# A change to a kernel

A Trainium2 kernel in raw Bass. Each change is traced through the code before it is run; then its result is given, and at the end why.

## The inputs

From the reference program:

~~~python
D_MODEL = 1024
BATCH = 1
SEQ = 256
DEPTH = 2
DEC_BATCH = 8
DEC_SEQ = 4
PAST_LEN = 2048
PAGE_SIZE = 128
N_A_LAYERS = (DEPTH + 1) // 2
N_B_LAYERS = DEPTH // 2
N_VRES = max(N_B_LAYERS - 1, 0)
CHUNK = 128
A_WIDTH = 2 * D_MODEL
A_GROUPS = 8
A_GROUP_DIM = A_WIDTH // A_GROUPS
HEAD_DIM = 64
N_HEADS = D_MODEL // HEAD_DIM
LORA_W = 64
LORA_A = 64
LORA_V = 32
LORA_G = 160
D_FF = 2816
N_EXPERTS = 8
TOP_K = 2
RMS_EPS = 1e-6
LN_EPS = 1e-5
GN_EPS = 64e-5
kernel_name = "gmlp_chunk_rwkv7_hybrid_step"
~~~

The reference program's inputs, by name, type and shape:

~~~text
x_prompt: float32 [1, 256, 1024]
x_sample: float32 [8, 4, 1024]
state_shift: float32 [1, 8, 1024]
state_wkv: float32 [1, 8, 16, 64, 64]
norm_mix_g: float32 [2, 1024]
norm_ffn_g: float32 [2, 1024]
norm_out_g: float32 [1024]
a_w_in: float32 [1, 1024, 4096]
a_b_in: float32 [1, 4096]
a_ln_g: float32 [1, 2048]
a_ln_b: float32 [1, 2048]
a_w_s: float32 [1, 8, 128, 128]
a_b_s: float32 [1, 8, 128]
a_w_out: float32 [1, 2048, 1024]
b_mu: float32 [1, 6, 1024]
b_w_rkv: float32 [1, 3, 1024, 1024]
b_w0: float32 [1, 1024]
b_w1: float32 [1, 1024, 64]
b_w2: float32 [1, 64, 1024]
b_a0: float32 [1, 1024]
b_a1: float32 [1, 1024, 64]
b_a2: float32 [1, 64, 1024]
b_v0: float32 [0, 1024]
b_v1: float32 [0, 1024, 32]
b_v2: float32 [0, 32, 1024]
b_g1: float32 [1, 1024, 160]
b_g2: float32 [1, 160, 1024]
b_k_k: float32 [1, 1024]
b_k_a: float32 [1, 1024]
b_r_k: float32 [1, 16, 64]
b_lnx_g: float32 [1, 1024]
b_lnx_b: float32 [1, 1024]
b_w_out: float32 [1, 1024, 1024]
f_w_gate: float32 [1, 1024, 2816]
f_w_up: float32 [1, 1024, 2816]
f_w_down: float32 [1, 2816, 1024]
m_router: float32 [1, 1024, 8]
m_w_gate: float32 [1, 8, 1024, 2816]
m_w_up: float32 [1, 8, 1024, 2816]
m_w_down: float32 [1, 8, 2816, 1024]
~~~

## The kernel

This version passes the check below. Parts that the changes do not touch are left out, as marked.

~~~python
from contextlib import ExitStack
import concourse.bass as bass
from concourse import mybir
ALU = mybir.AluOpType
ACT = mybir.ActivationFunctionType
AX_X = mybir.AxisListType.X
F32 = mybir.dt.float32
F32R = mybir.dt.float32r
I32 = mybir.dt.int32
U32 = mybir.dt.uint32
P = 128
D, DC = 1024, 8
NP_, NB, NS = 256, 8, 4
SMP = NB * NS
T = NP_ + SMP
TILES = ((0, 128), (128, 128), (256, 32))
# ... lines 17 to 21 left out
E_, CAP = 8, 96
# ... lines 23 to 27 left out
RING = 4
# ... lines 29 to 34 left out
def trunk_kernel(nc, a, out):
    with ExitStack() as ctx:
        def sb(name, shape, dt=F32):
            return ctx.enter_context(nc.sbuf_tensor(name, shape, dt))
        def sem(name):
            return ctx.enter_context(nc.semaphore(name))
        banks = [ctx.enter_context(nc.psum_tensor(f"bank{i}", [P, 512], F32)) for i in range(8)]
        xT = sb("xT", [P, DC, T])
        vec = sb("vec", [P, 256])
# ... lines 44 to 46 left out
        ones = sb("ones", [P, P])
# ... lines 48 to 50 left out
        rinv = sb("rinv", [P, T])
        with nc.sbuf_tensor("arena", [P, ARENA], F32) as arena:
            pass
        with ExitStack() as ff:
            def sbf(name, shape, dt=F32R):
                return ff.enter_context(nc.sbuf_tensor(name, shape, dt))
# ... lines 57 to 63 left out
        with ExitStack() as first:
            def sba(name, shape, dt=F32R):
                return first.enter_context(nc.sbuf_tensor(name, shape, dt))
# ... lines 67 to 75 left out
        with ExitStack() as second:
            def sbb(name, shape, dt=F32R):
                return second.enter_context(nc.sbuf_tensor(name, shape, dt))
# ... lines 79 to 84 left out
        with ExitStack() as third:
            third.enter_context(nc.sbuf_tensor("skip_f", [P, 19712], F32))
# ... lines 87 to 90 left out
        with nc.sbuf_tensor("hrow", [P, 4, D], F32) as hrow:
            hrow = hrow[:, 1:4, :]
        hH, hL = [sb(name, [P, FC, CAP], F32R) for name in ("hH", "hL")]
        with nc.sbuf_tensor("ytk", [P, 3, 2, D], F32) as ytk:
# ... lines 95 to 106 left out
        Dh = nc.dram_tensor("token_rows", (T, D), F32, kind="Internal").ap()
# ... lines 108 to 115 left out
        B = [RING * SLOT + DC * T * k for k in range(10)]
        TOK = B[9] + DC * T
        CHN = TOK + 9 * D
# ... lines 119 to 121 left out
        col, at = {}, 0
# ... lines 123 to 167 left out
        X = view(B[0] + 2048, D, "p (h t) -> p h t", h=H)
# ... lines 169 to 183 left out
        mskS = view(CHN + 7424, 2 * SMP, "p (r t) -> p r t", parts=2 * SMP, r=2)
        bmask = view(CHN + 7552, NB, parts=2 * SMP)
        router = view(CHN + 7560, 64, "p (k e) -> p k e", k=DC)
# ... lines 187 to 191 left out
        KBx = view(B[8], 2048, "p (k x b j) -> p k x b j", parts=2 * SMP, k=2, x=2, b=NB)
        MSq = view(CHN + 3072, D, "p (h r t) -> p h r t", parts=2 * SMP, h=H, r=2)
        W1q = view(CHN + 4096, 512, parts=2 * SMP)
        Qs = view(CHN + 4608, 256, "p (q r t) -> p q r t", q=4, r=2)
        XTq, Xq, T1q = [view(B[0] + 4352 + 512 * k, 512, "p (h t) -> p h t", parts=2 * SMP, h=H) for k in range(3)]
        SB = slice(SMP, 2 * SMP)
        wkvo = view(CHN + 1024 + 4 * T, 512, "p (c j) -> p c j", c=DC)
        h3T = tokens(B[8])
        def eview(off, n, pattern=None, parts=P, **kw):
            return view(off, n, pattern, parts=parts, mem=emem, **kw)
        tri = eview(0, P)
        slots_i = eview(128, CAP)
        exp_i = eview(224, E_)
        rbase = 256
        def rt3(k, dt=F32):
            v_ = eview(rbase + 32 * k, 27, "p (i e) -> p i e", i=3)
            return v_ if dt is F32 else v_.bitcast(dt)
        logit, top, topi, topf = rt3(0), rt3(1), rt3(2, U32), rt3(3)
        oh1, gate, chosen, place, wts = rt3(4), rt3(5), rt3(6), rt3(7), rt3(8)
        most = eview(rbase + 300, 2)
        most_i = eview(rbase + 302, 1).bitcast(I32)
        tokid = eview(rbase + 304, 3)
        pk = eview(rbase + 308, 6, "p (i k) -> p i k", i=3)
        pk1, pk2, pk3 = [eview(rbase + 316 + 8 * k, 6, "p (i k) -> p i k", i=3) for k in range(3)]
        ci = eview(rbase + 340, 6, "p (i k) -> p i k", i=3).bitcast(I32)
        ixi = eview(rbase + 348, E_).bitcast(I32)
# ... lines 218 to 224 stand in the diff
        psel = eview(rbase + 368, 48, "p (i k e) -> p i k e", i=3, k=2)
        S = {}
        for name in """const pool_order vec_in x_in wsS_in vec_ready tr_ready xt_ready sq_ready
            norm_sum rms_ready rinv_ready h_ready f_hi f_lo f_xh f_xl bias_lo sq_sum gr_ready ws_tr ws_copied ws_masked z_ready gelu_done
            v_tr v_evac v_aggr std_ready v_rstd v_norm mix_ready mix_done ao_ready ffg_ready ffu_ready
            sg_ready hf_ready fd_ready masks end_tr end_rows shift_out xx_ready mx_ready
            lo1_ready lo1_done lo2_ready lo2_done kvr_ready kvr_done kk_raw kk_sq kn_ready kn_root kk_chain
# ... lines 232 to 234 left out
            gn_root gn_add g_ready yg_ready wo_ready r_const edge_rows r_logit r_chain r_exp r_e r_sel r_pos r_most xtk_dve
            h_tr h_act h_dve e_sx e_ix e_it e_rows e_xtr e_xga e_xgd e_piece e_hi e_lo e_sg e_he e_htr e_hh e_hl e_ya e_yd
            e_yout hrow_out c_chain c_idx c_in c_add o_next o_std chunkv_out y_out q_pe q_act q_dve q_pool exp_ready scaled r_done rows_in
# ... lines 238 to 283 left out
        for n, (loads, _, _) in enumerate(pieces):
# ... lines 285 to 304 left out
        def norm_square(k, sq, c):
            nc.scalar.wait_ge(S["xt_ready"], DC * k + c + 1)
            nc.scalar.activation(sq[:, c, :], xT[:, c, :], ACT.Square).then_inc(S["sq_ready"], 1)
        def norm_root(k):
            nc.scalar.wait_ge(S["norm_sum"], k)
            nc.scalar.activation(rt[:, :], banks[6][:, 0:T], ACT.Sqrt, bias=eps[:, 0:1],
                                 scale=1.0 / D).then_inc(S["rms_ready"], 1)
# ... lines 312 to 315 left out
        def norm_dve(k, gain, dst):
            nc.vector.wait_ge(S["rms_ready"], k)
            nc.vector.reciprocal(rinv[:, :], rt[:, :]).then_inc(S["rinv_ready"], 1)
            nc.vector.wait_ge(S["rinv_ready"], k)
            for c in range(DC):
                nc.vector.scalar_tensor_tensor(
                    out=dst[:, c, :], in0=xT[:, c, :], scalar=vec[:, gain + c:gain + c + 1],
                    in1=rinv[:, :], op0=ALU.mult, op1=ALU.mult).then_inc(S["h_ready"], 1)
# ... lines 324 to 411 left out
        def bc(ap, axis, shape):
            return ap.unsqueeze(axis).to_broadcast(shape)
        def vec_rows(eng, lo, hi):
            at = 0
            for name, n in VEC_ROWS:
# ... lines 417 to 422 left out
                if lo <= at < hi:
                    eng.dma_start(vecrows[at % P:at % P + n, at // P, :], flat).then_inc(S["vec2_in" if lo else "vec_in"], 16)
# ... lines 425 to 427 left out
        def _(sp):
            sp.dma_start(xtok[:, 0, :], a["x_prompt"][0, 0:128, :]).then_inc(landed[RING], 16)
            sp.dma_start(xtok[:, 1, :], a["x_prompt"][0, 128:256, :]).then_inc(landed[RING + 1], 16)
            sp.dma_start(xtok[0:SMP, 2, :], a["x_sample"].rearrange("b t d -> (b t) d")).then_inc(landed[RING + 2], 16)
            def stream(lo, hi):
                for n in range(lo, hi):
                    if n >= RING:
                        _, name, value = pieces[n - RING]
# ... lines 436 to 442 left out
            sp.dma_start(lnG, a["a_ln_g"].to_broadcast([P, AW])).then_inc(S["rows_in"], 16)
            sp.dma_start(lnB, a["a_ln_b"].to_broadcast([P, AW])).then_inc(S["rows_in"], 16)
            sp.dma_start(bsB[:, :, 0:P], a["a_b_s"].to_broadcast([P, G, P])).then_inc(S["rows_in"], 16)
            sp.dma_start(router, a["m_router"][0].rearrange("(k p) e -> p k e", p=P)).then_inc(S["rows_in"], 16)
            stream(RING + 2, 24)
            sp.wait_ge(S["v_norm"], 3)
            sp.dma_start(out["chunk_v"].rearrange("a b t n -> (a b t) n"), vtok[0:SMP, 2, :]).then_inc(S["chunkv_out"], 16)
# ... lines 450 to 478 left out
                sp.wait_ge(S["e_ya"], rd * E_ + (e + 1))
                sp.wait_ge(S["e_yd"], rd * E_ + (e + 1))
                sp.dma_start(Dy[CAP * e:CAP * e + CAP, :], yS[0:CAP, :]).then_inc(S["e_yout"], 16)
            def e_round(rd):
                for g in range(ALL):
                    if g > EPIECES and g % EPIECES == 12:
                        y_store(rd, g // EPIECES - 1)
# ... lines 486 to 495 stand in the diff
                sp.dma_start(dst, ytk[0:n, i, 0, :]).then_inc(S["y_out"], 16)
            e_round(0)
            sp.wait_ge(S["r_most"], 2)
            with sp.If(sp.value_load(most_i[0:1, 0:1], min_val=0, max_val=T) > CAP):
                with sp.Fori(0, 2) as ps:
                    e_round(ps + 1)
                for i in range(3):
                    sp.wait_ge(S["h_dve"], 3 + i + 1)
                    store(i)
            with sp.Else():
                for i in range(3):
                    sp.wait_ge(S["h_dve"], 3 + i + 1)
                    if i:
                        sp.wait_ge(S["h_act"], 6 + i)
# ... lines 510 to 516 left out
        def _(pool):
            g = nc.gpsimd
            count = [0]
            def step(ins):
                count[0] += 1
                ins.then_inc(S["pool_order"], 1)
# ... lines 523 to 526 left out
            g.memset(ones[:, :], 1.0).then_inc(S["const"], 1)
# ... lines 528 to 533 left out
            step(g.memset(wsS[0:SMP], 0.0))
# ... lines 535 to 588 left out
            g.tensor_tensor(wa_mu.rearrange("p k (i n) -> p k i n", i=2), wa.rearrange("p k (i n) -> p k i n", i=2),
                            bc(mu_wa, 3, [P, DC, 2, LW]), ALU.mult).then_inc(S["masks"], 1)
# ... lines 591 to 594 left out
            g.tensor_copy(XT, bc(id64, 1, [P, 2 * H, 64]).rearrange("p (i h) t -> p i h t", i=2)).then_inc(S["masks"], 1)
            pool.wait_ge(S["masks"], 3)
            g.tensor_copy(XTq[SB], bc(id64[SB, SMP:2 * SMP], 1, [SMP, H, SMP])).then_inc(S["masks"], 1)
            def key_blocks(p):
                kk = Kk[0:2 * SMP, 2, P * p:P * p + P].rearrange("p (x j) -> p x j", x=2)
                g.tensor_tensor(KBx[:, p % 2], bc(kk, 2, [2 * SMP, 2, NB, HD]),
                                bc(bmask.unsqueeze(1), 3, [2 * SMP, 2, NB, HD]), ALU.mult).then_inc(S["q_pool"], 1)
# ... lines 602 to 610 left out
            for st in steps:
                if st[0] == "q_qs":
                    p = st[1]
                    q_wait(pool, "q_qs", p)
                    g.tensor_tensor(S0[p], S0[p], bc(pc[:, p, 4:12], 2, [P, NB, HD]), ALU.mult) \
# ... lines 616 to 623 left out
            step(g.memset(tri, 1.0))
            step(g.affine_select(out=tri, in_=tri, compare_op=ALU.is_gt, fill=0.0, base=0,
                                 pattern=[[1, P]], channel_multiplier=-1))
            g.iota(slots_i, pattern=[[1, CAP]], base=0, channel_multiplier=0,
                   allow_small_or_imprecise_dtypes=True).then_inc(S["r_const"], 1)
            g.iota(exp_i, pattern=[[1, E_]], base=0, channel_multiplier=0,
                   allow_small_or_imprecise_dtypes=True).then_inc(S["r_const"], 1)
            g.memset(chosen, 0.0).then_inc(S["r_const"], 1)
            g.memset(place, 0.0).then_inc(S["r_const"], 1)
            for i in range(3):
                g.iota(tokid[:, i:i + 1], pattern=[[0, 1]], base=P * i, channel_multiplier=1,
# ... lines 635 to 640 stand in the diff
            pool.dma_start(outg[:, :], a["norm_out_g"].rearrange("(o n) -> o n", o=1).to_broadcast([P, D])) \
                .then_inc(S["edge_rows"], 16)
            for c in range(DC):
                pool.wait_ge(S["r_chain"], c + 1)
                g.tensor_tensor(yT[:, c, :], yT[:, c, :], bonT[:, c, :], ALU.add).then_inc(S["gn_add"], 1)
            norm_add(3, tokens(B[9]))
            pool.wait_ge(S["edge_rows"], 48)
            pool.wait_ge(S["hrow_out"], 48)
            def e_round(rd):
                for e in range(E_):
# ... lines 651 to 653 left out
                    g.indirect_dma_start(out=xrow[:, e % 2, :], out_offset=None, in_=Dh[:, :],
# ... lines 655 to 664 left out
                for i, (_, n) in enumerate(TILES):
# ... lines 666 to 675 left out
            pool.wait_ge(S["r_most"], 2)
# ... lines 677 to 681 left out
        def _(act):
# ... lines 683 to 685 left out
            for i, (_, n) in enumerate(TILES):
# ... lines 687 to 692 left out
                nc.scalar.activation(xstat[0:n, 1, i:i + 1], xstat[0:n, 0, i:i + 1], ACT.Sqrt, bias=eps[0:n, 0:1],
                                     scale=1.0 / D).then_inc(S["std_ready"], 1)
            nc.scalar.activation(rt[:, 1:2], eps[:, 0:1], ACT.Gelu)
            act.wait_ge(S["vec_ready"], 1)
# ... lines 697 to 758 left out
            for c in range(DC):
                if c + 3 < DC:
                    o_w_high(c + 3)
                act.wait_ge(S["xt_ready"], DC + c + 1)
# ... lines 763 to 802 left out
            for n in range(16):
# ... lines 804 to 810 left out
                if n == 12:
# ... lines 812 to 814 left out
                    s_.activation(kkT, kkT, ACT.Exp, scale=-0.5).then_inc(S["kn_root"], 1)
            act.wait_ge(S["scan_ready"], DC + 1)
            s_.activation(dT, dT, ACT.Exp, scale=-DECAY).then_inc(S["exp_ready"], 1)
            act.wait_ge(S["kk_chain"], DC + 2)
            s_.activation(kkT, t1T, ACT.Exp, scale=-DECAY).then_inc(S["exp_ready"], 1)
            act.wait_ge(S["exp_ready"], 2)
            s_.activation(t1T, t1T, ACT.Exp, scale=DECAY).then_inc(S["exp_ready"], 1)
# ... lines 822 to 827 left out
            for st in steps:
# ... lines 829 to 835 left out
                elif k == "t1":
                    _, i, m = st
# ... lines 838 to 896 left out
                elif k == "gv":
                    c = st[1]
                    act.wait_ge(S["gn_var"], c + 1)
                    s_.activation(rstd[:, c, :], banks[4 + c % 2][:, 0:T], ACT.Ln, bias=eps[:, 2:3], scale=1.0 / HD) \
# ... lines 901 to 904 left out
                elif k == "gx":
                    act.wait_ge(S["gn_root"], DC)
                    for c in range(DC):
                        s_.activation(rstd[:, c, :], rstd[:, c, :], ACT.Exp, scale=-0.5).then_inc(S["gn_root"], 1)
            act.wait_ge(S["q_out"], 16 * DC)
            act.wait_ge(S["st_out"], 16)
            norm_act(3, tokens(B[9]))
            for n in range(0, 6, 2):
                act.wait_ge(S["h_tr"], n + 1)
                i, q = n // 2, n % 2
# ... lines 915 to 923 stand in the diff
                    act.wait_ge(S["e_piece"], rd * ALL + (g - HRING + 1))
                s_.activation(wH[:, g % HRING, :], ering[:, g % MRING, :], ACT.Copy).then_inc(S["e_hi"], 1)
            def e_x_high(rd, e):
                for j in range(2):
                    act.wait_ge(S["e_xtr"], rd * 2 * E_ + (2 * e + j + 1))
                    s_.activation(xgH[:, 4 * j:4 * j + 4, CAP * (e % 2):CAP * (e % 2) + CAP],
                                  banks[2 + j][:, 0:4 * CAP].rearrange("p (c s) -> p c s", c=4),
# ... lines 931 to 936 left out
            for n in range(0, 6, 2):
# ... lines 938 to 940 left out
                s_.activation(xtk[0:rows, i, 512 * q:512 * q + 512], banks[4 + n % 4][0:rows, :], ACT.Copy) \
                    .then_inc(S["h_act"], 1)
# ... lines 943 to 993 left out
            with act.Else():
# ... lines 995 to 1012 left out
                for i in (1, 2):
                    n = TILES[i][1]
                    act.wait_ge(S["r_chain"], r_first + i + 1)
                    act.wait_ge(S["o_next"], 9 + i)
                    s_.activation(ytk[0:n, i, 0, 0:512], ytk[0:n, i, 0, 0:512], ACT.Copy, scale=ost[0:n, 2, i:i + 1]) \
                        .then_inc(S["h_act"], 1)
        @block.vector
        def _(dve):
# ... lines 1021 to 1039 left out
            v.tensor_copy(vec[:, 0:P], banks[7][:, 0:P]).then_inc(S["vec_ready"], 1)
# ... lines 1041 to 1043 left out
            def a_w_low(n):
# ... lines 1045 to 1047 left out
                v.tensor_tensor(low, raw, inW[n % 3].bitcast(F32), ALU.subtract).then_inc(S["f_lo"], 1)
            def o_w_low(c):
# ... lines 1050 to 1052 left out
                v.tensor_tensor(low, raw, outW[c % 3].bitcast(F32), ALU.subtract).then_inc(S["f_lo"], 1)
# ... lines 1054 to 1059 left out
            def v_scale(i):
                n = TILES[i][1]
                dve.wait_ge(S["rows_in"], 64)
                v.scalar_tensor_tensor(out=vtok[0:n, i, :], in0=vtok[0:n, i, :], scalar=lnmv[0:n, i, 0:1],
                                       in1=lnG[0:n, :], op0=ALU.subtract, op1=ALU.mult).then_inc(S["v_rstd"], 1)
# ... lines 1065 to 1067 left out
            def x_columns(c):
                dve.wait_ge(S["tr_ready"], DC + 3 + c)
                v.tensor_copy(xT[:, c, :], banks[4 + c % 2][:, 0:T]).then_inc(S["xt_ready"], 1)
            dve.wait_ge(S["vec_ready"], 1)
            a_w_low(0)
            for c in range(DC):
                dve.wait_ge(S["h_ready"], c + 1)
                v.scalar_tensor_tensor(out=inL[:, c, :], in0=banks[c][:, 0:T], scalar=vcol("norm_mix_g", c), in1=inH[:, c, :].bitcast(F32),
                                       op0=ALU.mult, op1=ALU.subtract).then_inc(S["f_xl"], 1)
            for n in range(1, 32):
                a_w_low(n)
                if n == 21:
# ... lines 1080 to 1084 left out
                    v.tensor_copy(vec[:, P:VEC_N], banks[7][:, 0:VEC_N - P]).then_inc(S["vec_ready"], 1)
                if n == 22:
                    dve.wait_ge(S["vec_ready"], 2)
# ... lines 1088 to 1090 left out
                if n == 9:
                    dve.wait_ge(S["rows_in"], 64)
                    v.tensor_scalar(bsB[:, :, P:2 * P], bsB[:, :, 0:P], 1.0 / P, None, ALU.mult).then_inc(S["v_rstd"], 1)
                    v.tensor_scalar(bsB[:, :, NP_:T].rearrange("p g (b s) -> p g b s", s=NS),
                                    bc(bsB[:, :, 0:NS], 2, [P, G, NB, NS]), 1.0 / P, None, ALU.mult).then_inc(S["v_rstd"], 1)
# ... lines 1096 to 1113 left out
            v.tensor_tensor(bsL[:, :, :], bsB, bsH[:, :, :].bitcast(F32), ALU.subtract).then_inc(S["bias_lo"], 1)
            o_w_low(0)
            dve.wait_ge(S["gelu_done"], 32)
            for c in range(AC + 1):
# ... lines 1118 to 1122 left out
                if c:
                    dve.wait_ge(S["f_xh"], c)
                    v.tensor_tensor(vL[:, c - 1, :], vP[:, c - 1, :], vH[:, c - 1, :].bitcast(F32), ALU.subtract).then_inc(S["f_xl"], 1)
            def f_w_low(n):
                dve.wait_ge(S["f_hi"], W_LO + n + 1)
                w = f_words(n)
                v.tensor_tensor(fw[n % FRING][1][:, 0:w], fring[:, (F_GU + n) % RING, 0:w],
                                fw[n % FRING][0][:, 0:w].bitcast(F32), ALU.subtract).then_inc(S["f_lo"], 1)
            def f_x_low(c):
                dve.wait_ge(S["f_xh"], X_HI + c + 1)
                v.scalar_tensor_tensor(out=fxL[:, c, :], in0=xT[:, c, :], scalar=vcol("norm_ffn_g", c),
                                       in1=fxH[:, c, :].bitcast(F32), op0=ALU.mult, op1=ALU.subtract).then_inc(S["f_xl"], 1)
            for c in range(DC):
# ... lines 1136 to 1140 left out
                v.tensor_tensor(xT[:, c, :], banks[c % 4][:, 0:T], xT[:, c, :], ALU.add).then_inc(S["xt_ready"], 1)
# ... lines 1142 to 1144 left out
            def f_down(c):
                dve.wait_ge(S["fd_ready"], 2 * c + 2)
                v.tensor_tensor(sgF[:, c % 4, :], banks[c % 4][:, 0:T], rinv[:, :], ALU.mult).then_inc(S["gr_ready"], 1)
                dve.wait_ge(S["gr_ready"], FC + c + 1)
                v.tensor_tensor(xT[:, c, :], sgF[:, c % 4, :], xT[:, c, :], ALU.add).then_inc(S["xt_ready"], 1)
            for n in range(FPIECES):
                if n == 1:
                    dve.wait_ge(S["rms_ready"], 1)
                    v.reciprocal(rinv[:, :], rt[:, :]).then_inc(S["rinv_ready"], 1)
                    dve.wait_ge(S["rinv_ready"], 1)
                if n % 2 == 1 and n < 22:
                    for j in range(2):
                        m = n - 1 + j
                        dve.wait_ge(S["ffg_ready"], m + 1)
                        v.tensor_tensor(sgF[:, m % 4, :], banks[j][:, 0:T], rinv[:, :], ALU.mult).then_inc(S["gr_ready"], 1)
# ... lines 1160 to 1185 left out
            v.tensor_tensor(xxT[:, :, 1:NP_], hT[:, :, 0:NP_ - 1], hT[:, :, 1:NP_], ALU.subtract).then_inc(S["xx_ready"], 1)
# ... lines 1187 to 1190 left out
            v.tensor_tensor(xs[:, :, :, 0], shift, hs[:, :, :, 0], ALU.subtract).then_inc(S["xx_ready"], 1)
# ... lines 1192 to 1215 left out
            v.tensor_tensor(dT, t1T, dT, ALU.subtract).then_inc(S["scan_ready"], 1)
# ... lines 1217 to 1224 left out
            def at_ends(src, dst, ends):
                for lo, hi, s0, n, w in ((0, NP_, 0, 4, CH), (NP_, T, 4, NB, NS)):
                    v.tensor_tensor(dst[:, :, lo:hi].rearrange("p c (n s) -> p c n s", n=n),
                                    src[:, :, lo:hi].rearrange("p c (n s) -> p c n s", n=n),
                                    bc(ends[:, :, s0:s0 + n], 3, [P, DC, n, w]), ALU.mult).then_inc(S["scaled"], 1)
# ... lines 1230 to 1260 left out
            def gn_scale(c):
                dve.wait_ge(S["gn_root"], DC + c + 1)
                v.scalar_tensor_tensor(out=yT[:, c, :], in0=yT[:, c, :], scalar=vcol("b_lnx_g", c), in1=rstd[:, c, :],
                                       op0=ALU.mult, op1=ALU.mult).then_inc(S["r_chain"], 1)
            for st in steps:
                k = st[0]
                if k == "score":
                    _, i, g_ = st
                    n, b0 = 4 * i + g_, 6 if i else 2 * (g_ % 3)
                    for h2 in range(2):
                        dve.wait_ge(S["sc_ready"], 2 * n + h2 + 1)
                        v.tensor_tensor(MS[:, :, i, 4 * g_ + h2:4 * g_ + 4:2, :].rearrange("p s h t -> p h s t"),
                                        banks[b0 + h2][:, :].rearrange("p (h s t) -> p h s t", h=2, s=4),
                                        bc(msk, 1, [P, 2, 4, 64]), ALU.mult).then_inc(S["ms_ready"], 1)
# ... lines 1275 to 1281 left out
                elif k == "xl":
                    _, i, m = st
# ... lines 1284 to 1312 left out
                elif k == "q_score":
                    g_ = st[1]
                    q_wait(dve, "q_score", g_)
                    for h2 in range(2):
                        v.tensor_tensor(MSq[:, 8 * g_ + h2:8 * g_ + 8:2],
                                        banks[6 + h2][0:2 * SMP, 0:256].rearrange("p (q r t) -> p q r t", q=4, r=2),
                                        bc(mskS, 1, [2 * SMP, 4, 2, SMP]), ALU.mult).then_inc(S["q_dve"], 1)
                elif k == "q_xt0":
                    q_wait(dve, "q_ms", 1)
                    v.copy_predicated(XTq[SB], bc(lvl[SB, 0, 1, SB], 1, [SMP, H, SMP]).bitcast(I32), MSq[SB, :, 0, :]) \
                        .then_inc(S["q_dve"], 1)
                elif k == "q_x2":
                    g_ = st[1]
                    q_wait(dve, "q_x2", g_)
                    v.copy_predicated(XTq[SB, 8 * g_:8 * g_ + 8, :], bc(lvl[SB, 1, 1, SB], 1, [SMP, 8, SMP]).bitcast(I32),
# ... lines 1328 to 1346 left out
                    dve.wait_ge(S["g_ready"], c + 1)
                    v.tensor_tensor(yT[:, c, :], banks[c % 4][:, 0:T], yT[:, c, :], ALU.mult).then_inc(S["yg_ready"], 1)
            for c in range(DC):
                dve.wait_ge(S["wo_ready"], c + 1)
                v.tensor_tensor(xT[:, c, :], banks[(c + 4) % 8][:, 0:T], xT[:, c, :], ALU.add).then_inc(S["xt_ready"], 1)
            norm_dve(3, col["norm_ffn_g"] + 8, tokens(B[8]))
            chain = [DC]
            def link(ins):
# ... lines 1355 to 1379 stand in the diff
                o = CAP * (e % 2)
                for i, (_, n) in enumerate(TILES):
                    v.tensor_scalar(Sx[0:n, i, o:o + CAP], slots_i[0:n, :], place[0:n, i, e:e + 1],
                                    chosen[0:n, i, e:e + 1], ALU.is_equal, ALU.mult).then_inc(S["e_sx"], 1)
            def e_index(rd, e):
# ... lines 1385 to 1391 stand in the diff
            def e_w_low(rd, g):
                dve.wait_ge(S["e_hi"], rd * ALL + (g + 1))
                v.tensor_tensor(wL[:, g % HRING, :], ering[:, g % MRING, :], wH[:, g % HRING, :].bitcast(F32),
                                ALU.subtract).then_inc(S["e_lo"], 1)
            def e_x_low(rd, e):
                for j in range(2):
                    dve.wait_ge(S["e_xga"], rd * 2 * E_ + (2 * e + j + 1))
                    o = CAP * (e % 2)
                    v.tensor_tensor(xgL[:, 4 * j:4 * j + 4, o:o + CAP],
                                    banks[2 + j][:, 0:4 * CAP].rearrange("p (c s) -> p c s", c=4),
                                    xgH[:, 4 * j:4 * j + 4, o:o + CAP].bitcast(F32), ALU.subtract).then_inc(S["e_xgd"], 1)
# ... lines 1403 to 1407 left out
            def c_index(rd):
# ... lines 1409 to 1414 left out
                v.scalar_tensor_tensor(out=pk3, in0=topf[:, :, 0:2], scalar=float(CAP), in1=pk, op0=ALU.mult,
                                       op1=ALU.add).then_inc(S["c_chain"], 1)
                dve.wait_ge(S["c_chain"], base + 3)
                if main(rd):
                    v.scalar_tensor_tensor(out=pk2, in0=topf[:, :, 0:2], scalar=float(LAST), in1=pk2, op0=ALU.is_lt,
# ... lines 1420 to 1425 left out
            def last_slots():
                for i, (_, n) in enumerate(TILES):
                    for k in range(2):
                        v.scalar_tensor_tensor(out=w7[0:n, k, i:i + 1], in0=topf[0:n, i, k:k + 1], scalar=float(LAST),
                                               in1=wts[0:n, i, 3 + k:4 + k], op0=ALU.is_equal, op1=ALU.mult) \
                            .then_inc(S["o_next"], 1)
                dve.wait_ge(S["o_next"], 6)
                for i, (_, n) in enumerate(TILES):
                    v.tensor_tensor(w7[0:n, 2, i:i + 1], w7[0:n, 0, i:i + 1], w7[0:n, 1, i:i + 1], ALU.add).then_inc(S["o_next"], 1)
                dve.wait_ge(S["o_next"], 9)
                for i, (_, n) in enumerate(TILES):
# ... lines 1437 to 1467 left out
            for i, (_, n) in enumerate(TILES):
                dve.wait_ge(S["r_exp"], 3)
# ... lines 1470 to 1481 left out
            def e_round(rd):
# ... lines 1483 to 1489 left out
                for g in range(ALL):
# ... lines 1491 to 1502 left out
                    if i in HID_AT:
# ... lines 1504 to 1506 left out
                        v.tensor_tensor(hL[:, 4 * q:4 * q + nb, :], banks[6 + q % 2][:, 0:nb * CAP]
                                        .rearrange("p (j s) -> p j s", j=nb), hH[:, 4 * q:4 * q + nb, :].bitcast(F32),
                                        ALU.subtract).then_inc(S["e_hl"], 1)
# ... lines 1510 to 1528 left out
            with dve.If(dve.value_load(most_i[0:1, 0:1], min_val=0, max_val=T) > CAP):
                add_last(0)
                add_last(1)
                with dve.Fori(0, 2) as ps:
                    dve.wait_ge(S["c_add"], ps * 6 + 12)
                    dve.wait_ge(S["c_in"], ps * 96 + 96)
                    v.tensor_scalar(place, place, float(-CAP), None, ALU.add).then_inc(S["o_next"], 1)
# ... lines 1536 to 1538 left out
                for i, (_, n) in enumerate(TILES):
                    dve.wait_ge(S["o_std"], 2 * i + 2)
                    v.reciprocal(ost[0:n, 2, i:i + 1], ost[0:n, 1, i:i + 1]).then_inc(S["r_chain"], 1)
                    dve.wait_ge(S["r_chain"], r_first + i + 1)
                    v.scalar_tensor_tensor(out=ytk[0:n, i, 0, :], in0=xtk[0:n, i, :], scalar=ost[0:n, 2, i:i + 1],
                                           in1=outg[0:n, :], op0=ALU.mult, op1=ALU.mult).then_inc(S["h_dve"], 1)
            with dve.Else():
# ... lines 1546 to 1553 left out
                for i, (_, n) in enumerate(TILES):
                    dve.wait_ge(S["o_std"], 3 + 2 * i + 2)
                    link(v.reciprocal(ost[0:n, 2, i:i + 1], ost[0:n, 1, i:i + 1]))
                    lo = 512 if i else 0
                    dve.wait_ge(S["c_add"], 9 + i + 1)
                    v.scalar_tensor_tensor(out=ytk[0:n, i, 0, lo:D], in0=xtk[0:n, i, lo:D], scalar=ost[0:n, 2, i:i + 1],
                                           in1=outg[0:n, lo:D], op0=ALU.mult, op1=ALU.mult).then_inc(S["h_dve"], 1)
        @block.tensor
        def _(pe):
# ... lines 1563 to 1566 left out
            for i, (t0, n) in enumerate(TILES):
                pe.wait_ge(S["x_scaled"], 2 * i + 2)
                for c in range(DC):
                    if i == 0 and c == 7:
                        pe.wait_ge(S["vec_ready"], 1)
# ... lines 1572 to 1593 left out
            for n in range(16):
# ... lines 1595 to 1619 left out
                if 11 <= n < 15:
                    if n == 11:
                        pe.wait_ge(S["ws_copied"], 2)
                        pe.wait_ge(S["vec_ready"], 2)
                    for c in (2 * n - 22, 2 * n - 21):
                        if c >= 2:
                            pe.wait_ge(S["xt_ready"], c - 1)
# ... lines 1627 to 1647 left out
            for c in range(DC):
# ... lines 1649 to 1651 left out
                if c >= 4:
                    pe.wait_ge(S["xt_ready"], DC + c - 3)
# ... lines 1654 to 1659 left out
            for n in range(22):
# ... lines 1661 to 1664 left out
                for j in range(2):
                    if q:
                        pe.wait_ge(S["hf_ready" if up else "gr_ready"], 2 * q + j - 1)
                    else:
                        pe.wait_ge(S["xt_ready"], DC + 4 + 2 * up + j + 1)
# ... lines 1670 to 1677 left out
            for n in range(22, FPIECES):
                c, hf = (n - 22) // 2, n % 2
                n_piece[0] += 1
                if c >= 4:
                    pe.wait_ge(S["xt_ready"], 2 * DC + c - 3)
# ... lines 1683 to 1698 left out
            pe.wait_ge(S["xt_ready"], 3 * DC)
# ... lines 1700 to 1743 left out
            def to_tokens(m):
# ... lines 1745 to 1750 left out
                for n in range(6 * m, 6 * m + 6):
# ... lines 1752 to 1754 left out
                    t0, rows = TILES[i]
# ... lines 1756 to 1799 left out
            for st in steps:
                k = st[0]
                if k == "score":
                    _, i, g_ = st
# ... lines 1804 to 1810 left out
                    for p in (2 * g_, 2 * g_ + 1):
                        for m, src in enumerate((kT, aT)):
                            for h2, ch in ((0, 0), (1, 1), (0, 1), (1, 0)):
                                o, t0 = 256 * (p % 2), 128 * i + 64 * ch
# ... lines 1815 to 1828 left out
                elif k == "t1":
                    _, i, m = st
# ... lines 1831 to 1840 left out
                elif k == "xl":
                    _, i, m = st
# ... lines 1843 to 2066 left out
                elif k == "state":
                    pe.wait_ge(S["s_done"], 4)
                    q_wait(pe, "q_so", 6)
                    for p in range(DC):
                        for ch in BOTH:
                            mm = t.matmul(banks[6][ch, 64 * p:64 * p + 64], St[ch, 0, p, :], id64[ch],
                                          start=(p == 0), stop=True, skip_group_check=True)
# ... lines 2074 to 2099 left out
                            mm.then_inc(S["wo_ready"], 1)
            for q in range(2, 4):
                w = slot(arrived(), "p (k n) -> p k n", k=DC)
                for j in range(2):
                    c = 2 * q + j
                    for k in range(DC):
                        mm = t.matmul(banks[c - 4][:, 0:T], w[:, k, P * j:P * j + P], yT[:, k, :],
                                      start=(k == 0), stop=(k == DC - 1))
# ... lines 2108 to 2120 stand in the diff
                if n >= 4:
                    pe.wait_ge(S["h_act" if n % 2 == 0 else "h_dve"], 1)
                for j in range(4):
                    mm = t.transpose(banks[2 + n % 4][0:rows, P * j:P * j + P], h3T[:, 4 * q + j, t0:t0 + rows], ident[:, :])
# ... lines 2125 to 2141 stand in the diff
            pe.wait_ge(S["h_dve"], 3)
            def e_index(rd, e):
                pe.wait_ge(S["e_sx"], rd * 3 * E_ + 3 * (e + 1))
                o = CAP * (e % 2)
                for i, (_, rows) in enumerate(TILES):
                    mm = t.matmul(banks[3][0:CAP, 500:501], Sx[0:rows, i, o:o + CAP], tokid[0:rows, i:i + 1],
                                  start=(i == 0), stop=(i == 2))
                mm.then_inc(S["e_ix"], 1)
            e_index(0, 0)
            for n in range(6):
                i, q = n // 2, n % 2
                t0, rows = TILES[i]
                if n >= 4:
                    pe.wait_ge(S["h_act"] if n % 2 == 0 else S["xtk_dve"], 4 if n % 2 == 0 else 1)
                for j in range(4):
                    mm = t.transpose(banks[4 + n % 4][0:rows, P * j:P * j + P], xT[:, 4 * q + j, t0:t0 + rows], ident[:, :])
# ... lines 2158 to 2165 left out
            def product(dst, lhs, rhs, start, stop):
                for m, (l, r) in enumerate(((0, 0), (0, 1), (1, 0))):
                    mm = t.matmul(dst, lhs[l], rhs[r], start=(start and m == 0), stop=(stop and m == 2),
                                  skip_group_check=True)
# ... lines 2170 to 2185 left out
            def last_combine(hf):
                for t_, (t0, n) in enumerate(TILES):
                    t.matmul(banks[(0, 2, 6)[t_] + hf][0:n, :], SwT[:, t0:t0 + n], yS[0:CAP, 512 * hf:512 * hf + 512],
# ... lines 2189 to 2253 left out
            pe.wait_ge(S["h_act"], 6)
            pe.wait_ge(S["xtk_dve"], 3)
            pe.wait_ge(S["r_most"], 2)
# ... lines 2257 to 2278 left out
~~~

## The check

Each version is built for the chip and then run in the instruction-level simulator with its race detector on. The run must end, and the outputs must be finite and agree with the reference within bounds. A version can fail by a data race, a semaphore race, a deadlock, NaN or inf, wrong values, a read of memory that it has not written, or a refusal by the build. The simulator fills memory that was never written with NaN and refuses most reads of bytes that still belong to an earlier tile.

## Change 1, to the kernel above

~~~diff
--- before.py
+++ after.py
@@ -218,7 +218,8 @@
         ost = eview(rbase + 356, 9, "p (k i) -> p k i", k=3)
         w7 = eview(rbase + 476, 9, "p (k i) -> p k i", k=3)
         ost2 = eview(rbase + 486, 3)
-        r_first = DC + 3 * 5 + 3 + 3 * 5
+        r_first = DC + 13 + 2 + 3 * 5
+        rs3 = eview(rbase + 492, 3)
         SwT = view(CHN + 6848, T, parts=CAP)
         got = (rows2[:, 0, :], rows2[:, 1, :], ytk_rest)
         LAST = E_ - 1
@@ -486,10 +487,6 @@
                     expert_load(sp, rd, g)
                 if not main(rd):
                     y_store(rd, E_ - 1)
-            for i, (t0, n) in enumerate(TILES):
-                sp.wait_ge(S["h_act"], i + 1)
-                sp.wait_ge(S["h_dve"], i + 1)
-                sp.dma_start(Dh[t0:t0 + n, :], hrow[0:n, i, :]).then_inc(S["hrow_out"], 16)
             def store(i):
                 n = TILES[i][1]
                 dst = out["y_sample"].rearrange("b t d -> (b t) d") if i == 2 else out["y_prompt"][0, P * i:P * i + P, :]
@@ -635,6 +632,10 @@
                        allow_small_or_imprecise_dtypes=True).then_inc(S["r_const"], 1)
             g.memset(pk, 0.0).then_inc(S["r_const"], 1)
             g.memset(topf, 0.0).then_inc(S["r_const"], 1)
+            pool.wait_ge(S["rows_in"], 64)
+            pool.wait_ge(S["vec_ready"], 2)
+            gain3 = vec[:, col["norm_ffn_g"] + 8:col["norm_ffn_g"] + 16]
+            g.tensor_tensor(router, router, bc(gain3, 2, [P, DC, E_]), ALU.mult).then_inc(S["r_const"], 1)
             step(g.memset(yS[0:1, :], 0.0))
             for e in (LAST, E_):
                 pool.dma_start(Dy[CAP * e:CAP * e + 1, :], yS[0:1, :]).then_inc(S["edge_rows"], 16)
@@ -915,9 +916,13 @@
                 rows = TILES[i][1]
                 s_.activation(hrow[0:rows, i, 512 * q:512 * q + 512], banks[2 + n % 4][0:rows, :], ACT.Copy) \
                     .then_inc(S["h_act"], 1)
-            act.wait_ge(S["r_e"], 3)
+            for i, (t0, n) in enumerate(TILES):
+                act.wait_ge(S["h_act"], i + 1)
+                act.wait_ge(S["h_dve"], i + 1)
+                act.dma_start(Dh[t0:t0 + n, :], hrow[0:n, i, :]).then_inc(S["hrow_out"], 16)
+            act.wait_ge(S["r_e"], 5)
             for i, (_, n) in enumerate(TILES):
-                s_.activation(wts[0:n, i, 1:2], wts[0:n, i, 0:1], ACT.Exp).then_inc(S["r_exp"], 1)
+                s_.activation(wts[0:n, i, 1:2], wts[0:n, i, 0:1], ACT.Exp, scale=rs3[0:n, i:i + 1]).then_inc(S["r_exp"], 1)
             def e_w_high(rd, g):
                 act.wait_ge(landed[g % MRING], dense[g % MRING] + rd * (16 * ALL // MRING) + 16 * (g // MRING + 1))
                 if not (main(rd) and g < HRING):
@@ -1355,25 +1360,48 @@
                 chain[0] += 1
                 ins.then_inc(S["r_chain"], 1)
                 dve.wait_ge(S["r_chain"], chain[0])
+            def mark(ins):
+                chain[0] += 1
+                ins.then_inc(S["r_chain"], 1)
+            def settle():
+                dve.wait_ge(S["r_chain"], chain[0])
+            HALVES = ((0, 2, P), (2, 3, SMP))
             dve.wait_ge(S["r_const"], 9)
+            dve.wait_ge(S["r_logit"], 3)
+            for lo, hi, n in HALVES:
+                mark(v.tensor_copy(logit[0:n, lo:hi, 0:8],
+                                   banks[lo // 2][0:n, 8 * lo:8 * hi].rearrange("p (i e) -> p i e", e=E_)))
+            settle()
             for i, (_, n) in enumerate(TILES):
-                dve.wait_ge(S["r_logit"], 3)
-                link(v.tensor_copy(logit[0:n, i, 0:8], banks[i // 2][0:n, 8 * i:8 * i + 8]))
-                link(v.max(out=top[0:n, i, 0:8], in_=logit[0:n, i, 0:8]))
-                v.tensor_tensor(wts[0:n, i, 0:1], top[0:n, i, 1:2], top[0:n, i, 0:1], ALU.subtract).then_inc(S["r_e"], 1)
-                link(v.max_index(out=topi[0:n, i, 0:8], in_max=top[0:n, i, 0:8], in_values=logit[0:n, i, 0:8]))
-                link(v.tensor_copy(topf[0:n, i, 0:2], topi[0:n, i, 0:2]))
-                link(v.tensor_scalar(oh1[0:n, i, 0:8], exp_i[0:n, :], topf[0:n, i, 0:1], None, ALU.is_equal))
+                mark(v.max(out=top[0:n, i, 0:8], in_=logit[0:n, i, 0:8]))
+            settle()
+            for i, (_, n) in enumerate(TILES):
+                mark(v.max_index(out=topi[0:n, i, 0:8], in_max=top[0:n, i, 0:8], in_values=logit[0:n, i, 0:8]))
+            settle()
+            for lo, hi, n in HALVES:
+                mark(v.tensor_copy(topf[0:n, lo:hi, 0:2], topi[0:n, lo:hi, 0:2]))
+            settle()
+            for i, (_, n) in enumerate(TILES):
+                mark(v.tensor_scalar(oh1[0:n, i, 0:8], exp_i[0:n, :], topf[0:n, i, 0:1], None, ALU.is_equal))
+            settle()
+            for i, (_, n) in enumerate(TILES):
                 v.scalar_tensor_tensor(out=chosen[0:n, i, 0:8], in0=exp_i[0:n, :], scalar=topf[0:n, i, 1:2],
                                        in1=oh1[0:n, i, 0:8], op0=ALU.is_equal, op1=ALU.add).then_inc(S["r_sel"], 1)
+            for i, (_, n) in enumerate(TILES):
+                v.tensor_tensor(wts[0:n, i, 0:1], top[0:n, i, 1:2], top[0:n, i, 0:1], ALU.subtract).then_inc(S["r_e"], 1)
+            dve.wait_ge(S["r_logit"], 4)
+            for lo, hi, n in HALVES:
+                v.tensor_copy(rs3[0:n, lo:hi], banks[7][0:n, lo:hi]).then_inc(S["r_e"], 1)
             for n in range(1, 6, 2):
                 dve.wait_ge(S["h_tr"], n + 1)
                 i, q = n // 2, n % 2
                 rows = TILES[i][1]
                 v.tensor_copy(hrow[0:rows, i, 512 * q:512 * q + 512], banks[2 + n % 4][0:rows, :]).then_inc(S["h_dve"], 1)
             dve.wait_ge(S["r_pos"], 1)
-            for i, (_, n) in enumerate(TILES):
-                link(v.tensor_copy(place[0:n, i, 0:8], banks[1][0:n, 32 + 8 * i:40 + 8 * i]))
+            for lo, hi, n in HALVES:
+                mark(v.tensor_copy(place[0:n, lo:hi, 0:8],
+                                   banks[1][0:n, 32 + 8 * lo:32 + 8 * hi].rearrange("p (i e) -> p i e", e=E_)))
+            settle()
             def e_slots(rd, e):
                 if not main(rd) or e >= 2:
                     dve.wait_ge(S["e_ix"], rd * E_ + (e - 1))
@@ -1385,7 +1413,8 @@
                 dve.wait_ge(S["e_ix"], rd * E_ + (e + 1))
                 v.tensor_copy(ixi[0:CAP, e:e + 1], banks[3][0:CAP, 500:501]).then_inc(S["e_it"], 1)
             e_slots(0, 0)
-            v.reduce_max(most[:, 0:1], banks[1][:, 64:72], AX_X).then_inc(S["r_most"], 1)
+            dve.wait_ge(S["r_pos"], 2)
+            v.reduce_max(most[:, 0:1], banks[0][:, 64:72], AX_X).then_inc(S["r_most"], 1)
             e_index(0, 0)
             dve.wait_ge(S["r_most"], 1)
             v.tensor_copy(most_i, most[:, 0:1]).then_inc(S["r_most"], 1)
@@ -2108,13 +2137,20 @@
                     mm.then_inc(S["wo_ready"], 1)
             pe.wait_ge(S["xt_ready"], 3 * DC + 4)
             norm_pe(3, tokens(B[9]))
+            pe.wait_ge(S["r_const"], 10)
+            for k in range(DC):
+                pe.wait_ge(S["xt_ready"], 3 * DC + k + 1)
+                for i, (t0, n) in enumerate(TILES):
+                    mm = t.matmul(banks[i // 2][0:n, 8 * i:8 * i + 8], xT[:, k, t0:t0 + n], router[:, k, :],
+                                  start=(k == 0 and i != 1), stop=(k == DC - 1), skip_group_check=True)
+                    if k == DC - 1:
+                        mm.then_inc(S["r_logit"], 1)
+            pe.wait_ge(S["rinv_ready"], 3)
+            for i, (t0, n) in enumerate(TILES):
+                mm = t.matmul(banks[7][0:n, i:i + 1], rinv[0:1, t0:t0 + n], ones[0:1, 0:1], start=(i == 0), stop=True,
+                              skip_group_check=True)
+            mm.then_inc(S["r_logit"], 1)
             pe.wait_ge(S["h_ready"], 3 * DC)
-            pe.wait_ge(S["rows_in"], 64)
-            for i, (t0, n) in enumerate(TILES):
-                for k in range(DC):
-                    mm = t.matmul(banks[i // 2][0:n, 8 * i:8 * i + 8], h3T[:, k, t0:t0 + n], router[:, k, :],
-                                  start=(k == 0), stop=(k == DC - 1))
-                mm.then_inc(S["r_logit"], 1)
             for n in range(6):
                 i, q = n // 2, n % 2
                 t0, rows = TILES[i]
@@ -2125,17 +2161,16 @@
                 mm.then_inc(S["h_tr"], 1)
             pe.wait_ge(S["r_sel"], 3)
             pe.wait_ge(S["r_const"], 9)
-            first = True
-            for i, (_, n) in enumerate(TILES):
-                for j in range(i + 1):
-                    nj = TILES[j][1]
-                    lhs = tri[0:n, 0:n] if j == i else ones[0:nj, 0:n]
-                    t.matmul(banks[1][0:n, 32 + 8 * i:40 + 8 * i], lhs, chosen[0:nj, j, 0:8],
-                             start=first, stop=(j == i), skip_group_check=True)
-                    first = False
+            t.matmul(banks[1][:, 32:56].rearrange("p (i e) -> p i e", e=E_), tri, chosen[:, :, 0:8],
+                     start=True, stop=False, skip_group_check=True)
+            for i in (1, 2):
+                t.matmul(banks[1][:, 32 + 8 * i:40 + 8 * i], ones[:, :], chosen[:, 0, 0:8], start=False, stop=(i == 1),
+                         skip_group_check=True)
+            t.matmul(banks[1][:, 48:56], ones[:, :], chosen[:, 1, 0:8], start=False, stop=True, skip_group_check=True) \
+                .then_inc(S["r_pos"], 1)
             for j in range(3):
                 nj = TILES[j][1]
-                mm = t.matmul(banks[1][:, 64:72], ones[0:nj, :], chosen[0:nj, j, 0:8], start=False, stop=(j == 2),
+                mm = t.matmul(banks[0][:, 64:72], ones[0:nj, :], chosen[0:nj, j, 0:8], start=(j == 0), stop=(j == 2),
                               skip_group_check=True)
             mm.then_inc(S["r_pos"], 1)
             pe.wait_ge(S["h_act"], 3)
~~~

### Trace

1. The hunks in order.
- Setup: `r_first` becomes `DC + 13 + 2 + 15`; new `rs3` at `rbase + 492`, 3 words.
- SP: the three `hrow` to `Dh` stores and their `h_act`/`h_dve` waits go.
- Pool: waits on `rows_in` 64 and `vec_ready` 2, multiplies `router` by the gain in place, tenth `r_const`.
- ACT: issues the `Dh` stores, waits `r_e` 5, and Exp takes `scale=rs3`.
- DVE: routing becomes staged over tiles with `mark`/`settle`; logits come from banks 0 and 1, `rs3` from bank 7, `place` from bank 1.
- DVE: `most` reads bank 0, columns 64:72, after `r_pos` 2.
- PE: logits from `xT` and the scaled `router`, k outermost; `rinv` transposed into bank 7; fourth `r_logit`.
- PE: four position matmuls in bank 1, first `r_pos`; counts in bank 0, second `r_pos`.

2. Does `r_first` agree with the marks? `chain` starts at 8. The marks are logit copies 2, max 3, max_index 3, `topf` 2, `oh1` 3, which is 13; `place` adds 2. The old terms were 15 and 3, and the last 15 is unchanged. New value 38, against 41 before. ACT's and DVE's tail waits use `r_first`, so they move with it.

3. `rs3` occupies words 748 to 750 (256+492 on). `ost2` ends before 745, `w7` before 741, `psel` before 672. No printed eview overlaps. The size of `emem` is in left-out lines. Its writers are DVE's copies from bank 7: lo=0 fills rows 0:128 of columns 0:2, lo=2 fills rows 0:32 of column 2. ACT reads exactly `rs3[0:n, i:i+1]` after `r_e` 5, which is 3 subtractions plus 2 copies. A [P,1] scale is a legal ACT operand.

4. Pool's product. `gain3` is [128,8], broadcast on axis 2 to [128,8,8], the shape of `router`. SBUF only, legal on GpSimd. `router` is filled by SP under `rows_in`, four DMAs of 16, so 64 means all landed. `router` was loaded by a HWDGE queue from a float tensor; the Trainium skill's DMA page ties casts, a float32r destination included, to the GpSimd queue, so `router` is plain F32 and pairs with F32 `xT`. Count of `r_const`: iotas 2, memsets 2, `tokid` 3, `pk`, `topf` is 9; the product is 10. PE waits 10, DVE 9. One engine makes the increments in order. Both new waits concern early loads, so Pool is not held in a cycle.

5. Are banks 0 and 1 free at the logit matmuls? DVE reads them for c=4 and 5 (`banks[(c + 4) % 8]`), giving `xt_ready` 29 and 30, while k=0 waits only for 25. The question is closed by `norm_pe(3, ...)` ahead of it on the same queue: it sums all eight squares, and `norm_square` makes each on ACT after `xt_ready` 24+c+1, the last being 32. The body of `norm_pe` is left out, but a full sum needs square 8.

6. Written bits. k=0, i=0: start clears bank 0 over 128 rows, writes 0:8. k=0, i=1: no start, bits of 8:16 clear, overwrites. k=0, i=2: start in bank 1, rows 0:32, columns 16:24. k=3 and k=7 accumulate; k=7 increments `r_logit` to 1, 2, 3. Interleaving is sound because only one start falls in each bank.

7. Bank 7. `rinv[0:1, t0:t0+n]` as stationary [1,n], `ones[0:1,0:1]` moving, output [n,1], after `rinv_ready` 3. `norm_dve(3)` issues the third reciprocal and itself waits for 3. Row 0 carries the value needed if `banks[6]` is the ones-sum broadcast, which the use of all of `rinv` in `norm_dve` requires. Start only at i=0 clears all quadrants; i=1 and 2 overwrite. The bank's earlier reader is c=3, `xt_ready` 28, waited for. The next PE write is the n=3 `xT` transpose into bank 7, behind `h_dve` 3, which DVE gives after its `rs3` copies. Closed.

8. Values. The positive factor rinv does not change the top-2 order, and the gain sits in the router. The difference is raw; Exp multiplies it by `rs3`, which gives the old argument. `topf` and `topi` copies cover rows that were written: 128 for tiles 0 and 1, 32 for tile 2. Each read of a previous stage follows `settle()`; `chosen` reads `oh1` and `topf` after it.

9. Position matmuls. `tri` against `chosen[:, :, 0:8]` gives [128,3,8] into 32:56. Rows 32 to 127 of tile 2 are zero from Pool's memset, within `r_const` 9. Then ones × chosen 0 goes into i=1 and i=2, and ones × chosen 1 into 48:56, which is i=2. Tile 1 gets tile 0; tile 2 gets 0 and 1. Start at the first clears bank 1; its logits were read before `r_sel` 3. `place` reads 32:48 for 128 rows and 48:56 for 32.

10. Does DVE reading bank 1 after `r_pos` 1 collide with the counts PE still writes? Those go to bank 0. Bank 0's logits were copied before `r_sel`, and `start=(j == 0)` clears only bits. DVE reads the counts after `r_pos` 2, which PE gives without waiting for `e_sx`. Apart from the printed `last_combine`, PE's later users of bank 0 lie in left-out lines; PE has a printed `r_most` 2 wait, and `r_most` follows the count read on DVE.

11. Deadlock through ACT's new waits? ACT makes its copies n=0, 2, 4 first, so `h_act` reaches 3 without any of ACT's new waits; the copies need only PE's `h_tr`. DVE's copies need `r_logit` 4 and `h_tr`. PE needs `rinv_ready` 3, `h_ready` 24, then `h_act` 1 at n=4 and `h_dve` 1 at n=5. None needs ACT's store. `hrow_out` still reaches 48 for Pool, by one full total. `hH` and `hL` overlie `hrow`, but hidden values come after Pool's gathers, which wait for 48.

12. Removing SP's waits lets `e_round(0)` issue loads before `h_act` 3 and `h_dve` 3. Did those waits guard the bytes that the first loads fill? `expert_load` and the placement of `ering` are left out. What shows is that `stream` looks up the release of `pieces[n - RING]` for each slot, and ACT's `e_w_high` counts `landed` past `dense`. That points to releases per slot, not to the removed waits, but no printed line settles it. `y_store` has its own `e_ya` and `e_yd` waits.

13. Weighing: counts, written bits, banks and values all close on printed lines. The riskiest new PSUM access is the bank 0 count beside the bank 1 read, closed by `dve.wait_ge(S["r_pos"], 2)` and `r_sel` 3. The open places are SP's earlier expert loads, where a failure would be a data race, and the unseen size of `emem`. The forecast is a pass.

Verdict before the run: it passes the check (chance of passing: 70 in 100).

### Result

The version passed the check.

## Why change 1 passed

A near version failed with a data race:

~~~text
PsumBankConflict: PSUM bank conflict (core 0): DVE READ(bank1) and the earlier PE WRITE(bank1) both use PSUM bank 1, partitions 0-31, and nothing orders them: the earlier instruction is PE instruction #5537 and engine DVE is only synchronized with PE instructions through #5535.
Prior Instruction I-16517 :  PE Matmult out=[dt.float32@bank1_set+64:[[512, 128], [1, 8]]] in=[dt.float32@emem_set+457:[[1024, 128], [1, 8]], dt.float32@ones_set:[[128, 128], [1, 128]]] start_tensor_calc=False stop_tensor_calc=False tile_size=(128, 128) tile_position=(0, 0) 
[cut]
~~~

From that version to this one:

~~~diff
--- before.py
+++ after.py
@@ -1415,5 +1415,5 @@
             e_slots(0, 0)
             dve.wait_ge(S["r_pos"], 2)
-            v.reduce_max(most[:, 0:1], banks[1][:, 64:72], AX_X).then_inc(S["r_most"], 1)
+            v.reduce_max(most[:, 0:1], banks[0][:, 64:72], AX_X).then_inc(S["r_most"], 1)
             e_index(0, 0)
             dve.wait_ge(S["r_most"], 1)
@@ -2171,5 +2171,5 @@
             for j in range(3):
                 nj = TILES[j][1]
-                mm = t.matmul(banks[1][:, 64:72], ones[0:nj, :], chosen[0:nj, j, 0:8], start=False, stop=(j == 2),
+                mm = t.matmul(banks[0][:, 64:72], ones[0:nj, :], chosen[0:nj, j, 0:8], start=(j == 0), stop=(j == 2),
                               skip_group_check=True)
             mm.then_inc(S["r_pos"], 1)
~~~

The easiest place to break is the overlap of DVE's `place` copies with PE's count matmuls. DVE waits only for `r_pos` 1, which the last position matmul increments, then reads `banks[1]` columns 32:56. PE does not stop there: it issues three count matmuls before the second `r_pos`. What keeps them apart is `t.matmul(banks[0][:, 64:72], ...)`, with `start=(j == 0)`.

The near version wrote the counts to `banks[1][:, 64:72]`. Its message fits: output bank1+64, input emem+457, which is 256+192+9, `chosen` of tile 1, so the j=1 count matmul, #5537. DVE was synchronized through #5535, likely the matmul that carries the first `r_pos`, two earlier. The DVE instruction is not named in the visible text; it is likely a `place` copy, since the count read already waited for `r_pos` 2 in both versions.

The rule is the PSUM page's: two engines must be kept apart by bank and quadrant; other columns do not help. Bank 0 is free for the counts because its logits are copied and settled before the `r_sel` increments PE awaits, and the moved `reduce_max` waits for `r_pos` 2. In the kernel before the change PE made one `r_pos` increment after the counts, so the `place` read waited for them too. A chip run is not run.

The trace in hindsight. The forecast was right. Step 10 decided it: it asked whether the bank 1 read meets the count writes and closed it with "Those go to bank 0"; step 13 ranked that access riskiest. Recounted against the code: 41 to 38 for `r_first`, 13 marks, ten `r_const`, words 748 to 750, `xt_ready` 28, 29 and 30. Step 12 rested on left-out lines and inferred per-slot releases; steps 3, 5, 7 and 10 leave the `emem` size, the bodies of `norm_pe` and most of PE's later users of bank 0 unseen. The pass settles, for the simulator, the doubt over SP's earlier loads and the `emem` space.

To carry over. When a semaphore increment is moved earlier so that a PSUM reader can start sooner, list the producer's matmuls that follow the increment and come before the producer waits for that read, and check that none writes the bank and quadrant being read, whatever the columns.
